# A change to a kernel

A Trainium2 kernel in raw Bass. Each change is traced through the code before it is run; then its result is given, and at the end why.

## The inputs

From the reference program:

~~~python
D_MODEL = 1024
BATCH = 1
SEQ = 512
DEPTH = 1
POOL_WINDOWS = (2, 4, 8, 16)
POOL_GROUPS = len(POOL_WINDOWS)
POOL_GROUP_DIM = D_MODEL // 16
POOL_WIDTH = POOL_GROUPS * POOL_GROUP_DIM
ATTN_PATTERNS = ((128, 1), (512, 4), (2048, 16))
N_ATTN_GROUPS = len(ATTN_PATTERNS)
HEAD_DIM = 64
HEADS_PER_GROUP = 4
N_ATTN_HEADS = N_ATTN_GROUPS * HEADS_PER_GROUP
ATTN_WIDTH = N_ATTN_HEADS * HEAD_DIM
ATTN_OUT_WIDTH = HEADS_PER_GROUP * HEAD_DIM
ROPE_THETA = 10000.0
BLOCK = 128
N_BRANCHES = 2
IN_WIDTH = POOL_WIDTH + 3 * ATTN_WIDTH + N_BRANCHES * D_MODEL
D_FF = ((8 * D_MODEL // 3 + 255) // 256) * 256
N_MOD = 9
EPS = 1e-6
DEPTH_2 = 2
N_MIXERS = 2
N_CONV_LAYERS = (DEPTH_2 + N_MIXERS - 1) // N_MIXERS
N_ATTN_LAYERS = DEPTH_2 // N_MIXERS
CONV_WIDTH = 3
N_HEADS = 16
KV_LATENT = 128
N_IDX_HEADS = 8
IDX_DIM = 64
TOPK_MAX = 256
Q_BLOCK = 128
ATTN_IN_WIDTH = N_HEADS * KV_LATENT + KV_LATENT + N_IDX_HEADS * IDX_DIM + IDX_DIM + N_IDX_HEADS
N_BUCKETS = 32
def setup_inputs(seed=0):
    out = dict(first_inputs(seed))
    for name, value in second_inputs(seed + 1).items():
        if name != "x":
            out[name + "_2"] = value
    return out
def setup_inputs(seed=0):
    import zlib
    import numpy as np
    out = dict(_drawn_inputs(seed))
    spreads = {}
    factors = {'g_norm_ffn1': 4.297,
     'g_norm_mix': 4.205,
     'pool_scale': 2.729,
     'g_norm_ffn2': 4.483,
     'kv_norm_g_2': 8.0,
     'kidx_ln_g_2': 8.0,
     'kidx_ln_b_2': 8.0,
     'router_bg_2': 6.78,
     'router_be_2': 8.0}
    for name, (base, spread) in spreads.items():
        noise = np.random.default_rng([zlib.crc32(name.encode()), seed]).standard_normal(out[name].shape)
        drawn = base * np.exp(spread * noise) if base else spread * noise
        out[name] = __import__('jax').numpy.asarray(drawn.astype(out[name].dtype))
    for name, factor in factors.items():
        out[name] = (out[name] * factor).astype(out[name].dtype)
    return out
~~~

## The kernel

This version passes the check below. Parts that the changes do not touch are left out, as marked.

~~~python
from contextlib import ExitStack
import numpy as np
import concourse.bass as bass
from concourse import mybir
F32 = mybir.dt.float32
I32 = mybir.dt.int32
U32 = mybir.dt.uint32
F32R = mybir.dt.float32r
ALU = mybir.AluOpType
ACT = mybir.ActivationFunctionType
AXX = mybir.AxisListType.X
P = 128
SEQ = 512
D = 1024
KT = D // P
# ... lines 16 to 29 left out
IDX_DIM = 64
# ... lines 31 to 91 left out
        for half in range(2):
# ... lines 93 to 105 left out
        self.eng, self.sem, self.n = eng, sem, 0
# ... lines 107 to 111 left out
def build(nc, A, out):
    with ExitStack() as ctx:
# ... lines 114 to 116 left out
        def sem(name):
            if name not in _sems:
                _sems[name] = ctx.enter_context(nc.semaphore(name))
            return _sems[name]
        H = sb("H", [P, KT, SEQ])
        HT = H[:].rearrange("p k s -> p (k s)").rearrange("p (t d) -> p t d", t=TT)
        with nc.sbuf_tensor("U", [P, KT, SEQ], F32) as U:
            pass
        SEL = sb("picked", [P, TT, PAIRS], F32R)
        ROWS = U[:].rearrange("p k s -> p (k s)").rearrange("p (v d) -> p v d", v=4)
        AHEAD = U[:].rearrange("p k s -> p (k s)").rearrange("p (j n) -> p j n", j=2)
        PT4 = U[:].rearrange("p k s -> p (k s)").rearrange("p (g j n) -> p g j n", g=2, j=TT)
# ... lines 129 to 138 left out
        rw = sb("rw", [P, 2, KT, 72])
# ... lines 140 to 146 left out
        MV = lnst[:, 48:56].rearrange("p (t n) -> p t n", t=TT)
        SD, RS, NMR = lnst[:, 56:60], lnst[:, 60:64], lnst[:, 64:70]
        gpart = sb("gpart", [P, 4, KT])
        with nc.sbuf_tensor("arena", [P, 28544], F32) as arena, nc.sbuf_tensor("ring", [P, RING, CHUNK], F32) as ring:
# ... lines 151 to 153 left out
        bank = [ctx.enter_context(nc.psum_tensor(f"bank{i}", [P, 512], F32)) for i in range(8)]
        ident = keep[:, CC["ident"]:CC["ident"] + P]
        causal = keep[:, CC["causal"]:CC["causal"] + P]
        before = keep[:, CC["before"]:CC["before"] + P]
# ... lines 158 to 215 left out
        TB = area(26624, 3, SEQ)
# ... lines 217 to 283 left out
        def turned_banks(j, t):
            return tail_banks(t) if j == 1 else (bank[t], bank[4 + t])
        def tail_banks(t):
            at = (6, 0, 2, 4)[t]
            return bank[at], bank[at + 1]
        def ln_col(j, which, k):
            return col(("ln1_", "ln2_")[j % 2] + which, 8 * (j // 2) + k)
# ... lines 291 to 347 left out
        for j in range(4):
            for which, at in enumerate((1024, 2048, 0)):
# ... lines 350 to 379 left out
        for which in "ab":
            for n, slot in enumerate(slots[which]):
# ... lines 382 to 457 left out
        ATT = dict(mm=16, s=16, max=16, e=16, ri=16, p=16, tp=8, pt=8, pv=16, y=8)
# ... lines 459 to 466 left out
        def _(sp):
# ... lines 468 to 534 left out
            for t in range(TT):
                sp.wait_ge(sem("final"), t + 1)
                sp.dma_start(out[0, P * t:P * t + P], HT[:, t]).then_inc(sem("stored"), 16)
            sp.wait_ge(sem("stored"), 64)
        @block.gpsimd
        def _(pool):
# ... lines 541 to 547 left out
            for l in range(2):
                pool.dma_start(rw[:, l, :, 0:GROUPS], A["router_wg"][l].rearrange("(k p) n -> p k n", p=P))\
                    .then_inc(sem("rows"), 16)
                pool.dma_start(rw[:, l, :, GROUPS:72], A["router_we"][l].rearrange("(k p) n -> p k n", p=P))\
# ... lines 552 to 597 left out
            pool.tensor_tensor(PD, PD, PB[:, :, N], ALU.subtract).then_inc(sem("pool_d"), 1)
            for layer in range(2):
# ... lines 600 to 611 left out
                else:
# ... lines 613 to 627 left out
                    for t in range(TT):
                        st.did(pool.tensor_tensor(HT[:, t], HT[:, t], ROW2, ALU.mult))
# ... lines 630 to 632 left out
                    for t in range(TT):
                        pool.tensor_tensor(HT[:, t], HT[:, t], ROW2, ALU.add).then_inc(sem("resid"), 1)
        @block.scalar
        def _(act):
            st = Steps(act, sem("act_step"))
            A_ = nc.scalar.activation
            act.dma_start(par[:], A["params"]).then_inc(sem("par"), 16)
            act.dma_start(keep[:], A["consts"][:, 0:N_KEEP]).then_inc(sem("keep"), 16)
            def evac(dst, src, s):
                A_(dst, src, ACT.Copy).then_inc(sem(s), 1)
            act.wait_ge(sem("par"), 16)
            A_(csil[:], par[:, PC["c"]:PC["c"] + KT], ACT.Silu).then_inc(sem("csil"), 1)
            act.wait_ge(sem("x_in"), 16)
            for t in range(TT):
                st.did(A_(U[:, 2 * t:2 * t + 2], xtok[:, t].rearrange("p (a b) -> p a b", a=2), ACT.Square,
# ... lines 648 to 651 left out
            def weights_high(i, j=None, more=0):
# ... lines 653 to 658 left out
                A_(buf, ring[:, slots[which][n], 0:nk * cols], ACT.Copy).then_inc(sem("w_high"), 1)
            def tile_high(dst, src):
                A_(dst, src, ACT.Copy).then_inc(sem("t_high"), 1)
            def out_high(name, kts, rhs, dst, ready, norm_no=None):
                n = 2 * -(-kts // 4)
                for q in range(n):
# ... lines 665 to 668 left out
                    if kts > KT or q < n // 2:
# ... lines 670 to 672 left out
                        for k in range(k0, min(k0 + 4, kts)):
                            if q < n // 2:
                                ready(k)
# ... lines 676 to 680 left out
            def squares(i, tiles):
                for k in tiles:
                    act.wait_ge(sem("h"), 8 * (i - 1) + k + 1)
                    A_(U[:, k], H[:, k], ACT.Square).then_inc(sem("squares"), 1)
            def norm(i, shift, split=False):
# ... lines 686 to 688 left out
                A_(small[:, 56:57], epsc[:, 0:1], ACT.Sqrt)
# ... lines 690 to 692 left out
                A_(small[:, 48:52], bank[0][:, 0:4] if i else small[:, 60:64], ACT.Sqrt, scale=1.0 / D,
                   bias=epsc[:, 0:1]).then_inc(sem("root"), 1)
# ... lines 695 to 700 left out
                for k in range(KT):
                    act.wait_ge(sem("normed"), 8 * i + k + 1)
                    if split:
                        A_(UP[0][:, k], U[:, k], ACT.Identity, bias=shift(k)).then_inc(sem("t_high"), 1)
                        continue
                    A_(U[:, k], U[:, k], ACT.Identity, bias=shift(k)).then_inc(sem("u"), 1)
                    if k:
                        act.wait_ge(sem("u"), k)
                        tile_high(UM[0][:, k - 1], U[:, k - 1])
                if i == 1:
                    act.wait_ge(sem("u"), KT)
                    tile_high(UM[0][:, KT - 1], U[:, KT - 1])
            def ffn(i):
                a, silu, base, s0 = sem("ffn_a"), sem("ffn_silu"), FT * i, split_at[f"ffn{i}"]
                def tile(j, r):
                    act.wait_ge(a, j + (base + 1))
                    dst = G[:, j] if isinstance(j, int) else G[:, bass.ds(j, 1)].rearrange("p a s -> p (a s)")
                    A_(dst, bank[2 * (r % 2)][:], ACT.Silu).then_inc(silu, 1)
                weights_high(s0 + 2)
                for j in range(2):
                    tile(j, j)
                weights_high(s0 + 3)
                with act.Fori(0, 3) as it:
                    for r in range(3):
                        more = it * (16 if i else 32)
                        weights_high(s0 + 4 + 2 * r, it * 6 + (base + 2 * r + 2), more)
                        for s in range(2):
                            tile(it * 6 + (2 + 2 * r + s), s)
                        weights_high(s0 + 5 + 2 * r, it * 6 + (base + 2 * r + 4), more)
                weights_high(s0 + 22)
                for j in range(20, 22):
                    tile(j, j)
                def ready(k):
                    act.wait_ge(sem("ffn_g"), base + k + 1)
                    if k == 0:
                        act.wait_ge(sem("ffn_b"), base + FT)
                out_high(f"ffn{i}_out", FT, lambda k: G[:, k], UP, ready, 1 + 2 * i)
            def deviation(j, t):
                act.wait_ge(sem("mv"), 4 * j + t + 1)
                A_(SD[:, t:t + 1], MV[:, t, 1:2], ACT.Sqrt, bias=epsc[:, 1:2]).then_inc(sem("sd"), 1)
# ... lines 741 to 761 stand in the diff
                deviation(j, 0)
# ... lines 763 to 770 stand in the diff
                    if j in (0, 2) and t < 3:
                        rounded_tokens(j, t - 1)
                    if j == 1 and t >= 2:
                        rounded_rows(t - 2)
                if j < 3:
                    lifted(j, 3)
                if j == 1:
# ... lines 778 to 784 stand in the diff
                A_(ONES, ones[:], ACT.Copy).then_inc(sem("moe_ge"), 1)
                act.wait_ge(sem("moe_m"), 2 * l + 1)
                for t in range(TT):
                    A_(RK[:, 96 + 8 * t:104 + 8 * t], LG[:, t, 0:GROUPS], ACT.Exp, bias=RK[:, 64 + t:65 + t],
                       accum_out=RK[:, 68 + t:69 + t]).then_inc(sem("moe_ge"), 1)
                def residual_back(t):
                    act.wait_ge(sem("xt_low"), 4 * l + t + 1)
                    act.wait_ge(sem("resid_tp"), 4 * l + t + 1)
                    for h in range(2):
                        x = A_(HT[:, t, 512 * h:512 * h + 512], bank[RESID_BANKS[t][h]][:], ACT.Copy)
                    x.then_inc(sem("resid"), 1)
                residual_back(0)
                residual_back(1)
                act.wait_ge(sem("moe_m"), 2 * l + 2)
                A_(RK[:, 76:80], RK[:, 72:76], ACT.Exp).then_inc(sem("moe_ge"), 1)
                residual_back(2)
                residual_back(3)
                act.wait_ge(sem("ln_vectors"), 32)
                def gathered(i):
                    for h in range(2):
                        act.wait_ge(sem("turn_g"), i * 2 + (h + 1))
                        evac(XG[:, 512 * h:512 * h + 512], bank[2 + h][:], "turn_xg")
                def rows_low(i):
                    act.wait_ge(sem("turn_xtp"), i * 2 + 1)
                    for k in range(4):
                        x = A_(XW[:, k], bank[2][:, P * k:P * k + P], ACT.Identity, scale=gpart[:, l, k:k + 1],
                               bias=gpart[:, 2 + l, k:k + 1])
                    x.then_inc(sem("turn_xw"), 1)
                def spread_back(i):
                    act.wait_ge(sem("turn_oht"), i + 1)
                    A_(WL, bank[3][:, 0:1], ACT.Copy).then_inc(sem("turn_wl"), 1)
                    evac(OHT, bank[2][:], "turn_back")
                def gate_part(i, p):
                    act.wait_ge(sem("turn_ab"), i * 2 + (p + 1))
                    A_(SA[:, p], bank[p][:, 0:P], ACT.Silu).then_inc(sem("turn_silu"), 1)
# ... lines 820 to 823 left out
                def weighted(i):
                    act.wait_ge(sem("turn_wl"), i + 1)
                    for h in range(2):
                        act.wait_ge(sem("turn_y"), i * 2 + (h + 1))
                        A_(YH[:, h], bank[4 + h][:], ACT.Copy, scale=WL).then_inc(sem("turn_yh"), 1)
# ... lines 829 to 853 left out
            A_(sinT, TB[:, 0], ACT.Sin).then_inc(sem("tables"), 1)
            A_(cosT, TB[:, 1], ACT.Sin).then_inc(sem("tables"), 1)
# ... lines 856 to 874 left out
            for k in range(2):
                act.wait_ge(sem("yp_mm"), k + 1)
                A_(YP[:, k], bank[6 + k][:], ACT.Copy, scale=col("pool_scale", k)).then_inc(sem("yp"), 1)
            def branch_gate(g):
                act.wait_ge(sem("mix_tile"), MIX + g + 1)
                A_(GT[:, g], bank[7][:], ACT.Sigmoid).then_inc(sem("mix_evac"), 1)
            def exponential(p):
                for s in range(2):
                    u = 2 * p + s
                    act.wait_ge(sem("att_max"), u + 1)
                    A_(S1[:, u % 4], S1[:, u % 4], ACT.Exp, bias=small[:, u:u + 1],
                       accum_out=small[:, 16 + u:17 + u]).then_inc(sem("att_e"), 1)
            def scaled(p):
                for s in range(2):
                    u = 2 * p + s
                    act.wait_ge(sem("att_ri"), u + 1)
                    A_(S1[:, u % 4], S1[:, u % 4], ACT.Copy, scale=small[:, 32 + u:33 + u]).then_inc(sem("att_p"), 1)
            def turned(p):
                act.wait_ge(sem("att_tp"), p + 1)
                act.wait_ge(sem("att_pv"), 2 * p)
                for s in range(2):
                    st.did(A_(PT1[:, s, 0:512], bank[4 + s][:], ACT.Copy))
                A_(PT1[:, :, 512:768], bank[6][:].rearrange("p (s n) -> p s n", s=2), ACT.Copy).then_inc(sem("att_pt"), 1)
# ... lines 898 to 923 left out
            def residual(g):
                act.wait_ge(sem("side_tp"), g + 2)
                evac(HT[:, g // 2, 512 * (g % 2):512 * (g % 2) + 512], bank[6 + g % 2][:], "side_out")
# ... lines 927 to 945 left out
            A_(DS[:, 216:224], DS[:, 192:200], ACT.Sqrt).then_inc(sem("sdev"), 1)
# ... lines 947 to 951 left out
            def query(h):
                act.wait_ge(sem("dsa_q"), h + 1)
                A_(Q2[:, h], query_bank(h)[:], ACT.Copy, scale=-LATENT ** -0.5).then_inc(sem("q2"), 1)
# ... lines 955 to 961 left out
            for qb in range(1, TT):
                for h in range(IDX_HEADS):
# ... lines 964 to 966 left out
                    A_(IR[:, m % 2, 0:(qb + 1) * P], bank[m % 4][:, 0:(qb + 1) * P], ACT.Relu,
                       scale=IDX_DIM ** -0.5).then_inc(sem("idx_relu"), 1)
# ... lines 969 to 974 left out
            for i in range(len(units) + 3):
                if i < len(units):
                    n = (units[i][0] + 1) * P
                    act.wait_ge(sem("att_max"), ATT["max"] + i + 1)
                    A_(S2[:, i % 4, 0:n], S2[:, i % 4, 0:n], ACT.Exp, scale=-1.0, bias=DS[:, i:i + 1],
                       accum_out=DS[:, 64 + i:65 + i]).then_inc(sem("att_e"), 1)
                if 0 <= i - 1 < len(units):
# ... lines 982 to 984 left out
                    A_(S2[:, u % 4, 0:n], S2[:, u % 4, 0:n], ACT.Copy, scale=DS[:, 128 + u:129 + u])\
                        .then_inc(sem("att_p"), 1)
                if i >= 3:
                    u = i - 3
                    n = (units[u][0] + 1) * P
                    if u % 2 == 0:
# ... lines 991 to 993 left out
                        A_(probs(u), bank[2][:, 0:n].rearrange("p (j q) -> p j q", q=P), ACT.Copy)\
# ... lines 995 to 1004 left out
        def _(dve):
            st = Steps(dve, sem("dve_step"))
            TSc, STT, TTn = nc.vector.tensor_scalar, nc.vector.scalar_tensor_tensor, nc.vector.tensor_tensor
# ... lines 1008 to 1012 left out
            def ada(n, a, r, more=0, buf=AC):
# ... lines 1014 to 1019 left out
                for k in range(KT):
                    acc = buf[:, r % 2, k % 2]
                    if k < 2:
                        i = TSc(acc, w[:, k], csil[:, k:k + 1], None, ALU.mult)
# ... lines 1024 to 1042 left out
            def modulated_gates(i):
                a = 24 * i
                st.did(TSc(gates[:, 8 * i:8 * i + 8], mod[:, a + 16:a + 24], (0.5, 1.0, 0.5)[i], None, ALU.mult))
            def weights_low(i, j=None):
# ... lines 1047 to 1049 left out
                TTn(ring_low[:, n, 0:nk * cols], ring[:, n, 0:nk * cols], buf.bitcast(F32), ALU.subtract)\
                    .then_inc(sem("w_low"), 1)
            def tile_low(m, pair, at, src):
                dve.wait_ge(sem("t_high"), m + 1)
                TTn(pair[1][:, at], src, pair[0][:, at].bitcast(F32), ALU.subtract).then_inc(sem("t_low"), 1)
            def out_low(name, kts, rhs, pair, first_half, presum=None, idle=None, half_at=None):
                n = 2 * -(-kts // 4)
                m = tiles_at[name]
                for q in range(n):
# ... lines 1059 to 1070 left out
                    if presum is not None and q == min(n // 2 + 2, n - 1):
                        dve.wait_ge(sem("squares"), 8 * presum - 4)
                        st.did(TTn(U[:, 0], U[:, 0], U[:, 1], ALU.add))
                        st.did(TTn(U[:, 2], U[:, 2], U[:, 3], ALU.add))
                        st.wait()
                        TTn(U[:, 0], U[:, 0], U[:, 2], ALU.add).then_inc(sem("presum"), 1)
            def roots(i):
                dve.wait_ge(sem("root"), i + 1)
                seq(nc.vector.reciprocal(small[:, 52:56], small[:, 48:52]))
                for t in range(TT):
                    TSc(diag[:, t], ident, small[:, 52 + t:53 + t], None, ALU.mult).then_inc(sem("diag"), 1)
            def norm(i, gain, parts_of=None, shift=None):
                roots(i)
                dve.wait_ge(sem("rstd"), i + 1)
                def rest(k):
                    dve.wait_ge(sem("t_high"), tiles_at[parts_of] + k + 1)
                    high_part = UP[0][:, k].bitcast(F32)
                    if shift is None:
                        i = TTn(UP[1][:, k], U[:, k], high_part, ALU.subtract)
                    else:
                        i = STT(out=UP[1][:, k], in0=U[:, k], scalar=shift(k), in1=high_part,
                                op0=ALU.add, op1=ALU.subtract)
                    i.then_inc(sem("t_low"), 1)
                for k in range(KT):
                    STT(out=U[:, k], in0=H[:, k], scalar=gain(k), in1=bank[6][:],
# ... lines 1096 to 1138 left out
                        lambda: gated_add(f"ffn{i}_out", 6, 16 * i, 0), 1 + 2 * i, None if i else angles)
            def bank_ready(name, n, half, d):
                if half and d < 3:
                    dve.wait_ge(sem("out_bank"), 3 * OUTS.index(name) + d + 1)
                else:
                    dve.wait_ge(sem(name + "_used"), n * (half + 1))
            def gated_add(name, n, gate, half):
                for d in range(4):
                    k = 4 * half + d
                    bank_ready(name, n, half, d)
                    STT(out=H[:, k], in0=bank[k][:], scalar=gates[:, gate + k:gate + k + 1], in1=H[:, k],
                        op0=ALU.mult, op1=ALU.add).then_inc(sem("h"), 1)
            def deep_add(j, t, half, src):
                n = 4 * j + (4 + t if half else t) + 1
                h = HT[:, t, 512 * half:512 * half + 512]
                STT(out=h, in0=h, scalar=ALPHA, in1=src, op0=ALU.mult, op1=ALU.add).then_inc(sem("ht"), 1)
                dve.wait_ge(sem("ht"), n)
                st.did(nc.vector.bn_stats(BNS[:, t, 6 * half:6 * half + 6], h))
            def moments(j, t):
                st.wait()
                nc.vector.bn_aggr(MV[:, t], BNS[:, t]).then_inc(sem("mv"), 1)
            def normal(j, t):
                dve.wait_ge(sem("sd"), 4 * j + t + 1)
                seq(nc.vector.reciprocal(RS[:, t:t + 1], SD[:, t:t + 1]))
                if j == 1:
# ... lines 1164 to 1176 stand in the diff
                for h in range(2):
                    C = slice(512 * h, 512 * h + 512)
                    st.did(STT(out=HT[:, t, C], in0=tail_banks(t)[h][:], scalar=MV[:, t, 0:1], in1=ROWS[:, 2, C],
                               op0=ALU.subtract, op1=ALU.mult))
                dve.wait_ge(sem("sd"), 4 * j + t + 1)
                seq(nc.vector.reciprocal(RS[:, t:t + 1], SD[:, t:t + 1]))
                STT(out=HT[:, t], in0=HT[:, t], scalar=RS[:, t:t + 1], in1=ROWS[:, 3], op0=ALU.mult, op1=ALU.add)\
                    .then_inc(sem("final"), 1)
            def token_rest(j, t):
                dve.wait_ge(sem("xt"), 2 * j + t + 1)
                TTn(XTL[:, :, P * t:P * t + P], HT[:, t].rearrange("p (k a) -> p k a", k=KT),
# ... lines 1188 to 1206 stand in the diff
                    lifted(j, 3)
            def angles():
                dve.wait_ge(sem("rows"), 16 * 12)
                ang, k1, turn = TB[:, 0], TB[:, 1], TB[:, 2]
                big = 12582912.0
                seq(nc.vector.tensor_copy(ang, posi))
                seq(TSc(ang, ang, invf[:, 0:1], None, ALU.mult))
                seq(TSc(k1, ang, 1.0 / (2 * np.pi), big, ALU.mult, ALU.add))
                seq(TSc(k1, k1, big, None, ALU.subtract))
                c1 = 6.28125
                c2 = float(np.float32(np.round((2 * np.pi - c1) * 2 ** 22) / 2 ** 22))
                c3 = float(2 * np.pi - c1 - c2)
                for c in (c1, c2, c3):
                    seq(STT(out=ang, in0=k1, scalar=-c, in1=ang, op0=ALU.mult, op1=ALU.add))
                top = 3.1415925
                seq(TSc(k1, ang, float(np.pi / 2), None, ALU.add))
                seq(TSc(turn, k1, float(np.pi), float(-2 * np.pi), ALU.is_gt, ALU.mult))
                seq(TTn(k1, k1, turn, ALU.add))
                seq(TSc(k1, k1, top, -top, ALU.min, ALU.max))
                TSc(ang, ang, top, -top, ALU.min, ALU.max).then_inc(sem("angles"), 1)
            st.did(nc.vector.memset(CZ, 0.0))
            st.wait()
            nc.vector.tensor_copy(CZ[:, :, 0:1], csil[:].unsqueeze(2)).then_inc(sem("ada_cz"), 1)
            def vector(v):
# ... lines 1231 to 1246 left out
            for k in range(KT):
                STT(out=U[:, k], in0=H[:, k], scalar=gains[:, k:k + 1], in1=bank[6][:],
# ... lines 1249 to 1253 left out
            for k in range(KT):
                dve.wait_ge(sem("t_high"), tiles_at["ffn0"] + k + 1)
                STT(out=UP[1][:, k], in0=U[:, k], scalar=mod[:, k:k + 1], in1=UP[0][:, k].bitcast(F32),
                    op0=ALU.add, op1=ALU.subtract).then_inc(sem("t_low"), 1)
# ... lines 1258 to 1261 left out
            for k in range(KT):
# ... lines 1263 to 1266 left out
                tile_low(tiles_at["mix"] + k, UM, k, U[:, k])
# ... lines 1268 to 1361 left out
            for d in range(KT):
# ... lines 1363 to 1368 left out
                seq(TSc(cv, cu[:, 0:SEQ], col("conv_k", d), None, ALU.mult))
# ... lines 1370 to 1386 left out
            def moe(l):
# ... lines 1388 to 1412 left out
                st.did(TSc(back, counting[:, 0:8], -1.0, 8.0, ALU.mult, ALU.add))
# ... lines 1414 to 1420 left out
                TSc(negm, best, -1.0, None, ALU.mult).then_inc(sem("moe_m"), 1)
# ... lines 1422 to 1431 left out
                TTn(dif, best2, best1, ALU.subtract).then_inc(sem("moe_m"), 1)
# ... lines 1433 to 1451 left out
                def pick_weights(i):
                    dve.wait_ge(sem("turn_oh"), i + 1)
                    for j, w in enumerate((w0, w1)):
# ... lines 1455 to 1457 left out
                def rows_high(i):
                    dve.wait_ge(sem("turn_xtp"), i * 2 + 2)
                    for k in range(4, KT):
                        x = TSc(XW[:, k], bank[3][:, P * (k - 4):P * (k - 4) + P], gpart[:, l, k:k + 1],
# ... lines 1462 to 1473 left out
                seq(TSc(whole, top4, float(LANES - 1), None, ALU.add))
                seq(TSc(whole, whole, 5, None, ALU.arith_shift_right))
                seq(TSc(turns, whole, 1.0, None, ALU.max))
                seq(nc.vector.tensor_tensor_scan(cum, ones16, turns, 0.0, ALU.mult, ALU.add))
                if l == 0:
                    st.did(nc.vector.tensor_copy(TURNED, cum[:, QUADS - 1:QUADS]))
                    st.did(TSc(plan[:, 0:1], cum[:, QUADS - 1:QUADS], 0.0, None, ALU.add))
                else:
                    seq(TSc(whole, cum, TURNED, None, ALU.add))
                ended = whole if l else cum
                st.did(TSc(plan[:, 1:2], ended[:, QUADS - 1:QUADS], 1.0, None, ALU.subtract))
                seq(TSc(FREED[:, 1:QUADS], ended[:, 0:QUADS - 1], 1.0, None, ALU.subtract))
# ... lines 1486 to 1495 left out
                st.did(TSc(LANDS[:, of_layer], at_quad, 16.0, 16.0 + 16 * QUADS * l, ALU.mult, ALU.add))
                seq(TTn(before_it, since, before_it, ALU.subtract))
                seq(TSc(before_it, before_it, float(EXPERTS * LANES), None, ALU.mult))
# ... lines 1499 to 1501 left out
                def next_picks(i):
                    dve.wait_ge(sem("turn_oht"), i)
                    b = BASE[:, i:i + 1] if isinstance(i, int) else BASE[:, bass.ds(i, 1)]
                    TSc(NOW, PICK, b, None, ALU.subtract).then_inc(sem("turn_now"), 1)
# ... lines 1506 to 1511 left out
                def rest(i):
                    for h in range(2):
                        dve.wait_ge(sem("turn_yh"), i * 2 + (h + 1))
                        STT(out=YL[:, h], in0=bank[4 + h][:], scalar=WL, in1=YH[:, h].bitcast(F32),
                            op0=ALU.mult, op1=ALU.subtract).then_inc(sem("turn_yl"), 1)
                def collect(i, start=False):
# ... lines 1518 to 1520 left out
                    for t in range(TT):
                        if start:
                            dve.wait_ge(sem("resid"), 8 * l + t + 1)
                        for h in range(2):
                            dve.wait_ge(sem("turn_f"), i * 8 + (2 * t + h + 1))
                            H_ = HT[:, t, 512 * h:512 * h + 512]
# ... lines 1527 to 1546 left out
                def settled(t):
                    for h in range(2):
                        dve.wait_ge(sem("turn_f"), n * 8 + (2 * t + h + 1))
                        st.did(nc.vector.bn_stats(BNS[:, t, 6 * h:6 * h + 6], tail_banks(t)[h][:]))
                layer_norm(1 + 2 * l, settled)
                for h in range(2):
                    nc.vector.memset(NMR[:, 4 + h:5 + h], 0.0).then_inc(sem(f"turn_add{h}"), 4)
            moe(0)
            def row_rests(t):
# ... lines 1556 to 1558 left out
                TTn(UQ[1][:, :, C], U[:, :, C], UQ[0][:, :, C].bitcast(F32), ALU.subtract).then_inc(sem("t_low"), 1)
# ... lines 1560 to 1563 left out
            TSc(VB[0:HEADS2, 0:512], bank[4][0:HEADS2, :], -1.0, None, ALU.mult).then_inc(sem("vb"), 1)
            TSc(VB[0:HEADS2, 512:640], bank[5][0:HEADS2, 0:P], -1.0, None, ALU.mult).then_inc(sem("vb"), 1)
# ... lines 1566 to 1576 left out
            seq(TSc(DS[:, 192:196], DS[:, 192:196], 1.0 / LATENT, RMS_EPS, ALU.mult, ALU.add))
            for t in range(TT):
                at = 200 * (t % 2) + LATENT
                st.did(nc.vector.tensor_copy(KI[:, t, 0:64], bank[6 + t // 2][:, at:at + 64]))
                st.did(TSc(W8[:, t], bank[6 + t // 2][:, at + 64:at + 72], IDX_HEADS ** -0.5, None, ALU.mult))
# ... lines 1582 to 1585 left out
            seq(TSc(DS[:, 200:204], DS[:, 200:204], 1.0 / IDX_DIM, None, ALU.mult))
            for t in range(TT):
                st.did(TSc(KI[:, t, 0:64], KI[:, t, 0:64], DS[:, 200 + t:201 + t], None, ALU.subtract))
# ... lines 1589 to 1592 left out
            seq(TSc(DS[:, 196:200], DS[:, 196:200], 1.0 / IDX_DIM, LN_EPS, ALU.mult, ALU.add))
# ... lines 1594 to 1611 left out
            for qb in range(1, TT):
                n = (qb + 1) * P
                acc = SM[:, qb - 1, 0:n]
                for h in range(IDX_HEADS):
                    dve.wait_ge(sem("idx_relu"), m + 1)
                    w = W8[:, qb, h:h + 1]
                    if h == 0:
                        TSc(acc, IR[:, m % 2, 0:n], w, None, ALU.mult).then_inc(sem("idx_acc"), 1)
# ... lines 1620 to 1637 left out
            TSc(CAUSAL[:, 0], causal, -1.0, None, ALU.mult).then_inc(sem("mask"), 1)
            nc.vector.tensor_copy(IDENT[:, 0], ident).then_inc(sem("mask"), 1)
            for qb in range(1, TT):
                n = (qb + 1) * P
                TSc(MASK[:, qb - 1, 0:n], SM[:, qb - 1, 0:n], TAKEN / 2, -NEG, ALU.is_gt, ALU.mult)\
# ... lines 1643 to 1645 left out
            for i in range(len(units) + 8):
                if i < len(units):
# ... lines 1648 to 1650 left out
                    dve.wait_ge(sem("att_mm"), ATT["mm"] + i + 1)
# ... lines 1652 to 1682 left out
        def _(pe):
            mm, tp = nc.tensor.matmul, nc.tensor.transpose
            pe.wait_ge(sem("pool_step"), 1)
            def ada(a, r, at=4, buf=AC, half=None):
# ... lines 1687 to 1689 left out
                for j in range(2):
                    x = mm(bank[at + r % 2][:, P * j:P * j + P], buf[:, (r if half is None else half) % 2, 0, P * j:P * j + P],
                           ones[:], start=True, stop=True)
                x.then_inc(sem("ada_mm"), 1)
            def ada_rows(a):
# ... lines 1695 to 1698 left out
                for half in range(2):
                    for k in range(2):
                        at = 32 * ((2 * half + 2 * a + k) % 4)
                        x = mm(bank[4 + half][at:at + 32, :], CZ[:, 2 * (a % 4) + k], w[:, k, 512 * half:512 * half + 512],
                               start=(a % 4 < 2), stop=(a % 4 > 1))
                x.then_inc(sem("ada_mm"), 1)
            def ada_sums(v):
                for half in range(2):
                    pe.wait_ge(sem("ada_row"), 2 * v + half + 1)
                    for q in range(4):
                        c = 16 * v + 4 * half + q
                        x = mm(bank[7][:, c:c + 1], AROW[:, half, P * q:P * q + P], ones[:, 0:1], start=True, stop=True)
                x.then_inc(sem("ada_sum"), 1)
            def sums(i, k, first_, ready, n):
                pe.wait_ge(sem(ready), n)
                for t in range(TT):
                    x = mm(bank[0][:, t:t + 1], U[:, k, P * t:P * t + P], ones[:, 0:1],
# ... lines 1716 to 1718 left out
            def rstd(i):
                for t in range(TT):
                    pe.wait_ge(sem("diag"), TT * i + t + 1)
                    x = mm(bank[6][:, P * t:P * t + P], ones[:], diag[:, t], start=True, stop=True)
# ... lines 1723 to 1747 left out
            def passes(o, w, cols, x, first_, last_):
                for n, (a, b) in enumerate(((w[0], x[0]), (w[0], x[1]), (w[1], x[0]))):
                    i = mm(o, a[:, cols[0], cols[1]], b,
                           start=first_ and n == 0, stop=last_ and n == 2)
                return i
            def ffn(i):
                a, b, g, base, s0 = sem("ffn_a"), sem("ffn_b"), sem("ffn_g"), FT * i, split_at[f"ffn{i}"]
                def pair(c, r, it):
                    for s in range(2):
# ... lines 1757 to 1760 left out
                        if it is None and r == s == 0:
                            for k in range(KT):
                                pe.wait_ge(sem("t_low"), tiles_at[f"ffn{i}"] + k + 1)
                                for which, sm in enumerate((a, b)):
# ... lines 1765 to 1768 left out
                        for which, sm in enumerate((a, b)) if it is not None or r + s else ():
# ... lines 1770 to 1818 left out
                                sums(norm_no, 4, False, "squares", 8 * norm_no - 3)
            def token_output(name, kts, x, turn, logits):
                i, tl, n = split_at[name], tiles_at[name], kts // 4
                def product(half, c, k, t):
                    q = half * n + c
                    at = out_slot(name, q) + k - 4 * c
                    w = both(i + q)
                    for m, (a, b) in enumerate(((x[0], w[0]), (x[0], w[1]), (x[1], w[0]))):
                        last = mm(bank[4 * half + t][:], a[:, at, P * t:P * t + P], b[:, k - 4 * c, :],
                                  start=(k == m == 0), stop=(k == kts - 1 and m == 2))
                    return last
                def ready(half, c):
                    pe.wait_ge(sem("w_low"), i + half * n + c + 1)
                    pe.wait_ge(sem("t_low"), tl + 4 * c + 4 + (kts if half and kts > KT else 0))
                for half, c in [(0, c) for c in range(n)] + [(1, c) for c in range(n - 2)]:
                    ready(half, c)
                    for k in range(4 * c, 4 * c + 4):
                        for t in range(TT):
                            last = product(half, c, k, t)
                    last.then_inc(sem(name + "_used"), 1)
                for t in range(TT):
                    for c in (n - 2, n - 1):
                        if t == 0:
                            ready(1, c)
                        for k in range(4 * c, 4 * c + 4):
# ... lines 1844 to 1870 stand in the diff
            def rot(r):
                if r == 0:
                    pe.wait_ge(sem("mix_const"), 64)
                pe.wait_ge(sem("mix_evac"), r + 7)
                if r >= 2:
                    pe.wait_ge(sem("rope"), r - 1)
                src = Q[:, r] if r < 6 else K[:, r - 6]
                mm(bank[4 + r % 2][:], rotm, src, start=True, stop=True).then_inc(sem("rot"), 1)
            landed(pe, "a", mix_at[7])
            w = chunk("a", mix_at[7])
            for k in range(KT):
                pe.wait_ge(sem("u"), k + 1)
                for t in range(TT):
                    x = mm(bank[t][:, 0:256], U[:, k, P * t:P * t + P], w[:, k, :], start=(k == 0), stop=(k == KT - 1))
                    if k == KT - 1:
                        x.then_inc(sem("mix_tile"), 1)
                if k < KT - 1:
                    x.then_inc(sem("v_mm"), 1)
            for m in range(4, MIX):
                pe.wait_ge(sem("mix_evac"), m - 3)
                if m < 18:
                    c, j = (m - 4) // 2, m % 2
                    pe.wait_ge(sem("w_low"), split_at["mix"] + c + 1)
                    for k in range(KT):
                        if m == 4:
# ... lines 1896 to 1898 left out
                else:
# ... lines 1900 to 1902 left out
                    for k in range(KT):
                        w = [v[:, at:at + 2, 256 * k:256 * k + 256] for v, at in ((WHM, 1), (ring_low, lo))]
                        for n, (a, b) in enumerate(((UM[0], w[0]), (UM[0], w[1]), (UM[1], w[0]))):
                            x = mm(bank[m % 4][:].rearrange("p (g n) -> p g n", g=2), a[:, k, t:SEQ:CLASSES], b,
# ... lines 1907 to 1914 left out
            for k in range(2):
                mm(bank[6 + k][:], wpool[:, k], PD[:, k], start=True, stop=True).then_inc(sem("yp_mm"), 1)
            def scores(p):
                hp, c = p // CLASSES, p % CLASSES
                pe.wait_ge(sem("att_s"), 2 * p)
                for g in range(3):
                    for s in range(2):
# ... lines 1922 to 1924 left out
                        x = mm(dst, Q[R, 2 * g + hp, c:SEQ:CLASSES], keys, start=True, stop=True)
# ... lines 1926 to 1943 left out
            def values(p):
                hp, c = p // CLASSES, p % CLASSES
                pe.wait_ge(sem("att_pt"), p + 1)
                for j in range(6):
                    v = V[:, 0, j] if j < 4 else V[:, j - 3, c]
                    for s in range(2):
                        h = 2 * hp + s
                        x = mm(bank[4][64 * s:64 * s + 64, 0:P], v[:, 64 * h:64 * h + 64], PT1[:, s, P * j:P * j + P],
# ... lines 1952 to 1972 left out
            for d in range(KT):
# ... lines 1974 to 1977 left out
                for b, y in enumerate((YP, YA)):
                    for k in range(2):
                        x = mm(bank[4 + (2 * d + b) % 4][:], chunk("a", n + b)[:, k, P * d:P * d + P], y[:, k],
# ... lines 1981 to 1986 left out
            def residual(g):
# ... lines 1988 to 1990 left out
                for k in range(4):
                    x = tp(bank[6 + g % 2][:, P * k:P * k + P], U[:, 4 * (g % 2) + k, P * (g // 2):P * (g // 2) + P], ident)
# ... lines 1993 to 2021 left out
            def moe(l):
                def residual_back(t):
                    for h in range(2):
                        for k in range(4):
                            x = tp(bank[RESID_BANKS[t][h]][:, P * k:P * k + P], U[:, 4 * h + k, P * t:P * t + P], ident)
# ... lines 2027 to 2031 left out
                for t in range(TT):
                    for j in range(t + 1):
                        mm(bank[5][:, 64 * t:64 * t + 64], BEFORE if j == t else ONES, EA[:, j],
                           start=(j == 0), stop=(j == t))
                for j in range(TT):
                    x = mm(bank[5][:, 256:320], ONES, EA[:, j], start=(j == 0), stop=(j == 3))
# ... lines 2038 to 2041 left out
                def gather(i):
# ... lines 2043 to 2045 left out
                    for h in range(2):
                        for t in range(TT):
                            mm(bank[2 + h][:], OH[:, t], XTH[:, t, 512 * h:512 * h + 512], start=(t == 0), stop=False)
                            x = mm(bank[2 + h][:].rearrange("p (k a) -> p k a", k=4), OH[:, t],
# ... lines 2050 to 2057 left out
                def back(i):
# ... lines 2059 to 2061 left out
                    for t in range(TT):
                        x = mm(bank[3][:, 0:1], WS[:, t], ones[:, 0:1], start=(t == 0), stop=(t == TT - 1))
                    x.then_inc(sem("turn_oht"), 1)
                def up(i, p, landed16):
# ... lines 2066 to 2068 left out
                    for k in range(KT):
                        for e in range(2):
                            for f in range(2):
                                c0 = D_EXP * k + f
                                lanes_at = LANES * (2 * e + f)
                                x = mm(bank[p][lanes_at:lanes_at + LANES, 0:2 * P].rearrange("p (w n) -> p w n", w=2),
# ... lines 2075 to 2078 left out
                def turn(i):
                    for p in range(2):
                        pe.wait_ge(sem("turn_h"), i * 2 + (p + 1))
                        tp(bank[p][:, 256:384], HB[:, p], ident).then_inc(sem("turn_tp"), 1)
                def down(i, landed16):
# ... lines 2084 to 2088 left out
                    for h in range(2):
                        for f in range(2):
                            for e in range(QUAD):
                                x = mm(bank[4 + h][LANES * e:LANES * e + LANES, :],
# ... lines 2093 to 2095 left out
                def scatter(i, t, h, at):
                    for j, part in enumerate((YH, YL)):
                        x = mm(bank[at][:], OHT[:, P * t:P * t + P], part[:, h], start=(j == 0), stop=(j == 1))
# ... lines 2099 to 2105 left out
                def one_turn(i, landed16):
                    hidden_rows(i, landed16)
                    gather(i + 1)
                    turn(i)
# ... lines 2110 to 2133 left out
                def residual_in(t):
                    for h in range(2):
                        mm(tail_banks(t)[h][:], ident, HT[:, t, 512 * h:512 * h + 512], start=True, stop=False)
                def last_scatter(t, h):
                    for j, part in enumerate((YH, YL)):
                        x = mm(tail_banks(t)[h][:], OHT[:, P * t:P * t + P], part[:, h], start=False, stop=(j == 1))
# ... lines 2140 to 2142 left out
                up(n, 0, landed)
                back(n)
                for h in range(2):
                    pe.wait_ge(sem(f"turn_add{h}"), n * 4)
                residual_in(0)
                pe.wait_ge(sem("turn_back"), n + 1)
                residual_in(2)
                up(n, 1, landed)
                turn(n)
                pe.wait_ge(sem("turn_ht"), n * 2 + 2)
                residual_in(1)
                down(n, landed)
                for t in range(TT):
                    if t == 3:
                        residual_in(3)
                    for h in range(2):
                        if t == 0:
                            pe.wait_ge(sem("turn_yl"), n * 2 + (h + 1))
                        last_scatter(t, h)
                if l == 0:
                    turn_tokens(1, 0)
                    for t in range(1, TT):
                        turn_tokens(1, t)
                        latent(t - 1)
                    latent(3)
# ... lines 2168 to 2175 stand in the diff
                           start=(k == 0), stop=(k == KT - 1))
                x.then_inc(sem("kv_mm"), 1)
            moe(0)
            pe.wait_ge(sem("bias_dma"), 32)
            mm(bank[4][0:HEADS2, :], RB[0:BUCKETS], BKT[0:BUCKETS, 0:512], start=True, stop=True)
            mm(bank[5][0:HEADS2, 0:P], RB[0:BUCKETS], BKT[0:BUCKETS, 512:640], start=True, stop=True)\
                .then_inc(sem("vb_mm"), 1)
            for t in range(TT):
                pe.wait_ge(sem("t_high"), tiles_at["dsa_q"] + t + 1)
            for c in range(2):
                i = split_at["dsa_qi"] + c
                w = both(i)
                for n in range(2):
                    pe.wait_ge(*((sem("w_high"), i + 1), (sem("w_low"), i + 1))[n])
                    for j in range(2):
                        for k in range(KT):
                            mm(bank[2 * c + j][:], w[n][:, k, P * j:P * j + P], UQ[0][:, k], start=(k == n == 0), stop=False)
            for t in range(TT):
                pe.wait_ge(sem("t_low"), tiles_at["dsa_q"] + t + 1)
            for b in range(4):
                w = both(split_at["dsa_qi"] + b // 2)[0]
                for k in range(KT):
                    x = mm(bank[b][:], w[:, k, P * (b % 2):P * (b % 2) + P], UQ[1][:, k], start=False, stop=(k == KT - 1))
                x.then_inc(sem("qi_mm"), 1)
            i = split_at["dsa_q"]
# ... lines 2201 to 2203 left out
            for j in range(2):
                for k in range(KT):
                    for n in range(2):
                        mm(query_bank(j)[:], w[n][:, k, P * j:P * j + P], UQ[0][:, k], start=(k == n == 0), stop=False)
            for j in range(2):
                for k in range(KT):
                    x = mm(query_bank(j)[:], w[0][:, k, P * j:P * j + P], UQ[1][:, k], start=False, stop=(k == KT - 1))
# ... lines 2211 to 2223 left out
            for qb in range(1, TT):
                for h in range(IDX_HEADS):
# ... lines 2226 to 2231 left out
                    mm(bank[m % 4][:, 0:n], QI[R, h // 2, P * qb:P * qb + P], KIT[R, 0:n], start=True, stop=True)\
# ... lines 2233 to 2244 left out
            def logits(u):
                qb, h = units[u]
                n = (qb + 1) * P
                if u >= 2:
                    pe.wait_ge(sem("att_max"), ATT["max"] + u - 1)
                mm(bank[u % 2][:, 0:n], Q2[:, h, qb * P:qb * P + P], CKVT[:, 0:n], start=True, stop=False)
                mm(bank[u % 2][:, 0:n], IDENT[:, 0], MASK[:, qb - 1, 0:n] if qb else CAUSAL[:, 0], start=False, stop=True)\
                    .then_inc(sem("att_mm"), 1)
# ... lines 2253 to 2260 left out
            for i in range(len(units) + 7):
                if i < len(units):
                    logits(i)
# ... lines 2264 to 2272 left out
                if i >= 7 and g < 16 and j <= units[4 * g][0]:
# ... lines 2274 to 2279 left out
                    x = mm(bank[4 + g % 2][:], CKV[:, j], PT4[:, g % 2, j], start=(j == 0), stop=(j == qb))
# ... lines 2281 to 2315 left out
~~~

## The check

Each version is built for the chip and then run in the instruction-level simulator with its race detector on. The run must end, and the outputs must be finite and agree with the reference within bounds. A version can fail by a data race, a semaphore race, a deadlock, NaN or inf, wrong values, a read of memory that it has not written, or a refusal by the build. The simulator fills memory that was never written with NaN and refuses most reads of bytes that still belong to an earlier tile.

## Change 1, to the kernel above

~~~diff
--- before.py
+++ after.py
@@ -741,21 +741,19 @@
             def lifted(j, t):
                 act.wait_ge(sem("lt"), 8 * j + 2 * t + 1)
                 for k in range(4):
-                    x = A_(U[:, k, P * t:P * t + P], turned_banks(j, t)[0][:, P * k:P * k + P], ACT.Identity,
-                           scale=ln_col(j, "g", k), bias=ln_col(j, "b", k))
-                x.then_inc(sem("u_low"), 1)
+                    A_(U[:, k, P * t:P * t + P], turned_banks(j, t)[0][:, P * k:P * k + P], ACT.Identity,
+                       scale=ln_col(j, "g", k), bias=ln_col(j, "b", k)).then_inc(sem("u_low"), 1)
             def rounded_tokens(j, t):
-                act.wait_ge(sem("xn"), 4 * j + t + 1)
+                act.wait_ge(sem("xn"), 8 * j + 2 * t + 2)
                 evac(XTH[:, t], HT[:, t], "xt")
             def normal(t):
                 act.wait_ge(sem("nmr"), t + 1)
                 for h in range(2):
-                    x = A_(HT[:, t, 512 * h:512 * h + 512], tail_banks(t)[h][:], ACT.Identity, scale=RS[:, t:t + 1],
-                           bias=NMR[:, t:t + 1])
-                x.then_inc(sem("xn"), 1)
+                    A_(HT[:, t, 512 * h:512 * h + 512], tail_banks(t)[h][:], ACT.Identity, scale=RS[:, t:t + 1],
+                       bias=NMR[:, t:t + 1]).then_inc(sem("xn"), 1)
             def rounded_rows(t):
-                act.wait_ge(sem("u_high"), 4 + t + 1)
-                act.wait_ge(sem("u_low"), 4 + t + 1)
+                act.wait_ge(sem("u_high"), 16 + 4 * t + 4)
+                act.wait_ge(sem("u_low"), 16 + 4 * t + 4)
                 A_(UQ[0][:, :, P * t:P * t + P], U[:, :, P * t:P * t + P], ACT.Copy).then_inc(sem("t_high"), 1)
             def layer_norm(j):
                 A_(small[:, 56:57], epsc[:, 1:2], ACT.Sqrt)
@@ -763,8 +761,12 @@
                 if j == 1:
                     normal(0)
                 for t in range(1, TT):
+                    hurried = j in (0, 2) and t == 3
+                    if hurried:
+                        lifted(j, 2)
+                        rounded_tokens(j, 2)
                     deviation(j, t)
-                    if j < 3:
+                    if j < 3 and not hurried:
                         lifted(j, t - 1)
                     if j == 1:
                         normal(t)
@@ -778,7 +780,6 @@
                     rounded_rows(2)
                     rounded_rows(3)
                 if j in (0, 2):
-                    rounded_tokens(j, 2)
                     rounded_tokens(j, 3)
             def moe(l):
                 A_(BEFORE, before, ACT.Copy).then_inc(sem("moe_ge"), 1)
@@ -1164,13 +1165,14 @@
                     STT(out=NMR[:, t:t + 1], in0=MV[:, t, 0:1], scalar=-1.0, in1=RS[:, t:t + 1], op0=ALU.mult,
                         op1=ALU.mult).then_inc(sem("nmr"), 1)
                     return
-                TSc(HT[:, t], HT[:, t], MV[:, t, 0:1], RS[:, t:t + 1], ALU.subtract, ALU.mult).then_inc(sem("xn"), 1)
+                for h in range(2):
+                    x = HT[:, t, 512 * h:512 * h + 512]
+                    TSc(x, x, MV[:, t, 0:1], RS[:, t:t + 1], ALU.subtract, ALU.mult).then_inc(sem("xn"), 1)
             def lifted(j, t):
                 dve.wait_ge(sem("lt"), 8 * j + 2 * t + 2)
                 for k in range(4):
-                    x = TSc(U[:, 4 + k, P * t:P * t + P], turned_banks(j, t)[1][:, P * k:P * k + P],
-                            ln_col(j, "g", 4 + k), ln_col(j, "b", 4 + k), ALU.mult, ALU.add)
-                x.then_inc(sem("u_high"), 1)
+                    TSc(U[:, 4 + k, P * t:P * t + P], turned_banks(j, t)[1][:, P * k:P * k + P],
+                        ln_col(j, "g", 4 + k), ln_col(j, "b", 4 + k), ALU.mult, ALU.add).then_inc(sem("u_high"), 1)
             def stored(j, t):
                 if t == 0:
                     dve.wait_ge(sem("ln_vectors"), 96)
@@ -1188,19 +1190,18 @@
                     XTH[:, t].rearrange("p (k a) -> p k a", k=KT).bitcast(F32), ALU.subtract).then_inc(sem("xt_low"), 1)
             def layer_norm(j, second_half):
                 for t in range(TT):
+                    hurried = j in (0, 2) and t == 3
+                    if hurried:
+                        lifted(j, 2)
                     second_half(t)
                     moments(j, t)
                     if j == 3:
                         dve.wait_ge(sem("mv"), 4 * j + t + 1)
                         stored(j, t)
                         continue
-                    hurried = j in (0, 2) and t == 3
-                    if hurried:
-                        normal(j, t)
-                    if t:
+                    if t and not hurried:
                         lifted(j, t - 1)
-                    if not hurried:
-                        normal(j, t)
+                    normal(j, t)
                     if j in (0, 2) and t in (1, 2):
                         token_rest(j, t - 1)
                 if j < 3:
@@ -1844,27 +1845,30 @@
                             last = product(1, c, k, t)
                         if t == TT - 1:
                             last.then_inc(sem(name + "_used"), 1)
+                            if c == n - 2:
+                                turn(2)
                     if t < TT - 1:
                         last.then_inc(sem("out_bank"), 1)
-                    if t >= 1:
-                        turn(t - 1)
-                    if t >= 2:
-                        logits(t - 2)
+                        if t:
+                            turn(t - 1)
+                        if t == 2:
+                            logits(0)
+                logits(1)
+                logits(2)
                 turn(3)
-                logits(2)
                 logits(3)
             def turn_tokens(j, t):
-                pe.wait_ge(sem("xn"), 4 * j + t + 1)
                 for h in range(2):
+                    pe.wait_ge(sem("xn"), 8 * j + 2 * t + h + 1)
                     for k in range(4):
                         x = tp(turned_banks(j, t)[h][:, P * k:P * k + P], HT[:, t, P * (4 * h + k):P * (4 * h + k) + P], ident)
                     x.then_inc(sem("lt"), 1)
             def logits_of(l, t):
-                pe.wait_ge(sem("u_low"), 8 * l + t + 1)
-                pe.wait_ge(sem("u_high"), 8 * l + t + 1)
-                for k in range(KT):
-                    x = mm(bank[0][:, 72 * t:72 * t + 72], U[:, k, P * t:P * t + P], rw[:, l, k],
-                           start=(k == 0), stop=(k == KT - 1))
+                for k in range(4):
+                    for half, ready in enumerate(("u_low", "u_high")):
+                        pe.wait_ge(sem(ready), 32 * l + 4 * t + (k if t else 3) + 1)
+                        x = mm(bank[0][:, 72 * t:72 * t + 72], U[:, 4 * half + k, P * t:P * t + P], rw[:, l, 4 * half + k],
+                               start=(k == half == 0), stop=(k == 3 and half == 1))
                 x.then_inc(sem("moe_logits"), 1)
             ffn(0)
             norm(1)
@@ -2168,8 +2172,8 @@
             def latent(t):
                 if t == 0:
                     landed(pe, "b", 0)
-                pe.wait_ge(sem("u_low"), 4 + t + 1)
-                pe.wait_ge(sem("u_high"), 4 + t + 1)
+                pe.wait_ge(sem("u_low"), 16 + 4 * t + 4)
+                pe.wait_ge(sem("u_high"), 16 + 4 * t + 4)
                 at = 200 * (t % 2)
                 for k in range(KT):
                     x = mm(bank[6 + t // 2][:, at:at + 200], U[:, k, P * t:P * t + P], chunk("b", 0)[:, k],
~~~

### Trace

1. The diff, in order.
 - ACT `lifted`: one `u_low` increment per k, four per token.
 - ACT `rounded_tokens`: `xn` threshold becomes `8*j + 2*t + 2`.
 - ACT `normal` (j=1): one `xn` per half.
 - `rounded_rows`: thresholds `16 + 4*t + 4`.
 - ACT `layer_norm`: for j in (0,2), t=3, `lifted(j, 2)` and `rounded_tokens(j, 2)` move ahead of `deviation(j, 3)`; the late `rounded_tokens(j, 2)` goes.
 - DVE `normal`: two half-row TSc in place on HT, two `xn`. DVE `lifted`: four `u_high` per token.
 - DVE `layer_norm`: `lifted(j, 2)` moves ahead of `second_half(3)`.
 - PE `token_output`: `turn(2)` goes inside the t=3 products; logits order changes.
 - `turn_tokens`: `xn` wait per half. `logits_of`: waits per k, order k then half.
 - `latent`: new thresholds.

2. `xn` counts. j=0 gives 8 from DVE, j=1 gives 8 from ACT, j=2 gives 8 from DVE; j=3 takes `continue` before `normal`. Token t, half h therefore completes at 8j+2t+h+1. For j=0, t=0: 1, 2. For j=1, t=2: 13, 14. For j=2, t=3: 23, 24. `turn_tokens` waits exactly these, and `rounded_tokens` waits 8j+2t+2, both halves. These agree.

3. `u_low` and `u_high`. Each of j=0,1,2 adds 16. Layer 1 logits belong to j=2, base 32 = `32 * l`. For l=1, t=2, k=1 the wait is 32+8+2=42, the increment of U[:, 1] or U[:, 5] for token 2. `latent` and `rounded_rows` at t=0 wait 20 and at t=3 wait 32, the ends of tokens 0 and 3 of j=1. The order of `lifted` calls remains 0,1,2,3 on both engines. The Trainium skill gives ACT and DVE queues as strict FIFO, so the k-th count on one engine names the k-th write.

4. Could the first half's transpose run into the second half's write? PE half 0 reads HT columns 0:512 of token t; the other TSc or ACT write goes to 512:1024. For j=1, the transposes of half 0 write `tail_banks(t)[0]`, whose ACT read produced the `xn` just waited for; ACT's remaining read is `tail_banks(t)[1]`, another bank. PE waits for the second count before writing there. For j=0 or 2, half 0 writes bank[t] and half 1 bank[4+t]; DVE's `second_half(t)` precedes its `normal(t)`. No collision.

5. DVE operands: `normal` still waits `sd` and puts the reciprocal through `seq`; MV was complete before ACT produced `sd`. Both TSc take the same [P,1] scalars and write disjoint halves in place, exactly overlapping source and destination. Legal SBUF operands.

6. Does `logits_of(l, 0)` overwrite bank 0 while token 0 is still being lifted from it? Its target is bank[0] columns 0:72, and `turned_banks(j, 0)` is bank 0 and bank 4. The expression `(k if t else 3) + 1` gives 4 at t=0, so the very first matmul waits for all four ACT reads of bank 0. For t=1..3, lifting uses banks 1..3 and 5..7, so per-k waits suffice. This closes by the `else 3`.

7. Accumulation flags: order is (k0,h0),(k0,h1),...,(k3,h1). `start=(k == half == 0)` is true only for the first, `stop` only for the last. Eight matmuls, one group, columns 72t to 72t+72. A later group's start clears bits but not data, as the Trainium skill's PSUM page states, and the earlier groups are closed. The sum runs in another order, an fp32 rounding difference only.

8. `turn(2)` between c=n-2 and c=n-1 of t=3: the open group is bank 7; transposes write banks 2 and 6. The Trainium skill bounds `first_mm` to its own bank, so bank 7's partial sum survives. Bank 6 was read by DVE's second half for token 2 before `xn` reached 8j+5, and bank 2 is the same token's first half, consumed earlier by the moments chain. `last` is rebound by the next product, so the `_used` increments stay on products: two at t=3.

9. Deadlock at the tail, j=0.
 - PE: t=0 products, out_bank. t=1 products, out_bank, turn(0) waits xn 1,2. t=2 products, out_bank, turn(1) waits xn 3,4, logits(0) waits u 4.
 - DVE: t=0 second_half, moments, normal(0). t=1 second_half, moments, lifted(0) on lt 2, normal(1), token_rest(0). t=2 second_half, moments, lifted(1) on lt 4, normal(2), token_rest(1). t=3 lifted(2) on lt 6, then second_half(3).
 - PE then does c=n-2, turn(2) on xn 5,6, already produced without token 3, giving lt 5,6.
 - ACT: deviation(0); deviation(1), lifted(0), rounded 0; deviation(2), lifted(1), rounded 1; lifted(2) on lt 5, rounded 2 on xn 6; deviation(3) on mv 4.
 Every wait points backwards.

10. Is the end also acyclic? PE finishes c=n-1, then logits(1) on u 8, logits(2) on u 12, both produced before either engine needs token 3's normalisation. turn(3) waits xn 7,8 from normal(3), which needs bank 7, its final product already issued, and sd 4 from ACT. Then lifted(3) gives u 16 and logits(3) runs. `xt` is still incremented in order 0,1,2,3, so token_rest waits keep their meaning. It cannot hang here.

11. Earlier writes: U columns 256:384 and XTH[:, 2] are now written while token 3's products may run. If the product operands shared those bytes, this would race. The arena areas are in lines left out. The passing version already writes U columns of tokens 0 and 1 and XTH[:, 0:2] with later products outstanding; this does not fix the place of XTH[:, 2], so that part stays unproved, though no printed line shows an overlap. The HT source of `rounded_tokens(j, 2)` is complete at xn 8j+6.

12. `row_rests` and Pool's HT multiply have waits in lines left out. Pool's in-place multiply must follow the PE transposes, which `lt` counts, and `lt` is unchanged. Nothing printed shows a stale threshold.

13. Weighing: counts, banks, flags and order agree. The riskiest new access is logits(0) into bank 0 with split waits, closed by `(k if t else 3)`, next the transposes inside bank 7's open group, closed by separate banks. Residual doubt lies in the unseen placement of XTH and unseen waits. The forecast is a pass.

Verdict before the run: it passes the check (chance of passing: 84 in 100).

### Result

The version passed the check. It also gave the right result on a Trainium2 chip.

## Why change 1 passed

A near version failed with a data race:

~~~text
PsumBankConflict: PSUM bank conflict (core 0): PE WRITE(bank0) and the earlier Activation READ(bank0) both use PSUM bank 0, partitions 0-31, and nothing orders them: the earlier instruction is Activation instruction #462 and engine PE is only synchronized with Activation instructions through #459.
Prior Instruction I-1867 : ACT Activation out=[dt.float32@U_set+1536:[[4096, 128], [1, 128]]] in=[dt.float32@bank0_set+384:[[512, 128], [1, 128]], dt.float32@par_set+157:[[202, 128], [1, 1]], dt.float32@par_set+141:[[202, 128], [1, 1]], 0] func=ActivationFunctionType.Identity  update:S[u_low]++1
[cut]
~~~

From that version to this one:

~~~diff
--- before.py
+++ after.py
@@ -1867,5 +1867,5 @@
                 for k in range(4):
                     for half, ready in enumerate(("u_low", "u_high")):
-                        pe.wait_ge(sem(ready), 32 * l + 4 * t + k + 1)
+                        pe.wait_ge(sem(ready), 32 * l + 4 * t + (k if t else 3) + 1)
                         x = mm(bank[0][:, 72 * t:72 * t + 72], U[:, 4 * half + k, P * t:P * t + P], rw[:, l, 4 * half + k],
                                start=(k == half == 0), stop=(k == 3 and half == 1))
~~~

The easiest place to break is the first logits matmul of token 0. Its target is `bank[0][:, 72 * t:72 * t + 72]`, and for j = 0 or 2 `turned_banks(j, 0)` gives `bank[0]` as the bank that the Activation engine's `lifted` reads four times. The change gives each read its own `u_low` increment, so counts 1 to 4 of a layer name k = 0 to 3 of token 0.

`32 * l + 4 * t + (k if t else 3) + 1` makes the k = 0 wait ask for 4 at layer 0 (36 at layer 1). All four reads are then done before PE writes bank 0. For t = 1 to 3 the lifted banks are 1 to 3 and 5 to 7, so waiting per k is enough.

The near version had `k + 1`: PE could write bank 0 after count 1. The message shows this. The unordered read is instruction #462, at bank0+384 = 3 × 128, with output at U+1536 = 3 × 512: k = 3 of token 0. PE was synchronized only through #459, which is likely the k = 0 read, three instructions earlier.

The rule is in the message and on the Trainium skill's PSUM page: engines conflict by bank and quadrant, so the changed order of the U slices alone is not enough.

The trace in hindsight. The forecast was right. Step 6 decided it: it asked whether `logits_of(l, 0)` meets the lift of token 0 in bank 0, and closed the question with `(k if t else 3) + 1`, the one expression in which the near version differs. Step 8 also holds: the open group is in bank 7, while `turn(2)` writes banks 2 and 6. 

Step 11 rested on left-out lines for the placement of XTH[:, 2], and step 12 for the waits of Pool and `row_rests`. The simulator pass settles that no race was flagged there in this run; the right result on the chip is a separate observation.

To carry over. When one wait for a whole token is split into waits per slice, check the bank that the consumer writes as well as the slices that it reads: if the producer still reads that bank for later slices, the first write must wait for the last read.
